# A change to a kernel

A Trainium2 kernel in raw Bass. Each change is traced through the code before it is run; then its result is given, and at the end why.

## The inputs

From the reference program:

~~~python
D_MODEL = 1024
BATCH = 1
SEQ = 512
DEPTH = 1
N_MEM = 256
D_MIX = D_MODEL
POOL_WIDTH = D_MIX // 2
POOL_WINDOWS = (2, 4, 8, 16)
POOL_GROUPS = len(POOL_WINDOWS)
POOL_GROUP_DIM = POOL_WIDTH // POOL_GROUPS
SGU_WIDTH = D_MIX - POOL_WIDTH
SGU_HEADS = 4
SGU_HEAD_DIM = SGU_WIDTH // SGU_HEADS
CHUNK = 128
D_IN_PROJ = POOL_WIDTH + 2 * SGU_WIDTH
XATTN_HEADS = 4
XATTN_HEAD_DIM = D_MODEL // XATTN_HEADS
D_FF = 2816
CONV_WIDTH = 3
EPS = 1e-6
ATTN_HEADS = 8
HEAD_DIM = 64
ATTN_WIDTH = ATTN_HEADS * HEAD_DIM
CONV_WIDTH_2 = D_MODEL - ATTN_WIDTH
CONV_KERNEL = 31
FFN_KERNEL = 3
BLOCK_Q = 128
IN_WIDTH = 3 * ATTN_WIDTH + 2 * CONV_WIDTH_2
_drawn_inputs = setup_inputs
def setup_inputs(seed=0):
    out = dict(first_inputs(seed))
    for name, value in second_inputs(seed + 1).items():
        if name != "x":
            out[name + "_2"] = value
    return out
def setup_inputs(seed=0):
    import zlib
    import numpy as np
    out = dict(_drawn_inputs(seed))
    spreads = {}
    factors = {'sgu_g': 3.735,
     'sgu_b': 2.856,
     'norm_xattn_g': 8.0,
     'mem_norm_g': 7.955,
     'conv_b': 4.377,
     'norm1_g_2': 5.606,
     'q_norm_g_2': 8.0,
     'k_norm_g_2': 8.0,
     'conv_dw_b_2': 8.0,
     'conv_ln_g_2': 24.484,
     'conv_ln_b_2': 47.431,
     'norm2_g_2': 5.4,
     'ffn_dw_b_2': 31.167,
     'norm_ffn_g': 3.893}
    for name, (base, spread) in spreads.items():
        noise = np.random.default_rng([zlib.crc32(name.encode()), seed]).standard_normal(out[name].shape)
        drawn = base * np.exp(spread * noise) if base else spread * noise
        out[name] = __import__('jax').numpy.asarray(drawn.astype(out[name].dtype))
    for name, factor in factors.items():
        out[name] = (out[name] * factor).astype(out[name].dtype)
    return out
~~~

## The kernel

This version passes the check below. Parts that the changes do not touch are left out, as marked.

~~~python
from contextlib import ExitStack
import concourse.bass as bass
import numpy as np
from concourse import mybir
F32 = mybir.dt.float32
F32R = mybir.dt.float32r
ACT = mybir.ActivationFunctionType
ALU = mybir.AluOpType
AX = mybir.AxisListType
P = 128
D = 1024
DT = D // P
SEQ = 512
ST = SEQ // P
MEM = 256
MT = MEM // P
FF = 2816
FT = FF // P
# ... lines 19 to 23 left out
HD = 64
TAPS = 31
# ... lines 26 to 28 left out
AUX = 4
# ... lines 30 to 42 left out
X_SCORES = (6, 4)
X_VALUES = 2
# ... lines 45 to 57 left out
QK = V2 + 4
# ... lines 59 to 61 left out
USE_LAG = 4
# ... lines 63 to 72 left out
NORM_MIX, NORM_MEM, NORM_XATTN, NORM_FFN, NORM_ONE, NORM_FINAL, NORM_TWO = range(7)
# ... lines 74 to 97 left out
def build(nc, a_mem, a_x, a_cols, a_mats, a_corr, a_w, a_out):
    ctx = ExitStack()
    with ctx:
        def sb(name, shape, dt=F32):
            return ctx.enter_context(nc.sbuf_tensor(name, shape, dt))
        def sem(name):
            return ctx.enter_context(nc.semaphore(name))
# ... lines 105 to 138 left out
        def x_value_part(half, hd, m, d):
            at = (hd % 2) * 2 * P + d * P
            return half[:, 4 + 2 * (hd // 2) + m, at:at + P]
# ... lines 142 to 145 left out
        q2 = units(0, 4).rearrange("p (m t) -> p m t", t=SEQ)
        k2 = units(4, 4).rearrange("p (m t) -> p m t", t=SEQ)
# ... lines 148 to 153 left out
        cols = sb("cols", [P, N_COLS])
        corr = sb("corr", [P, 4, PAD])
        gain_12 = sb("gain_12", [P, DT])
        square_12 = sb("square_12", [P, DT])
        ident = sb("ident", [P, P])
        ones = sb("ones", [P, 1])
        pair_ones = sb("pair_ones", [P, P])
        eps_q = sb("eps_q", [P, 1])
        eps_one = sb("eps_one", [P, 1])
        minus_half = sb("minus_half", [P, 8])
        mask_incl = sb("mask_incl", [P, P])
        far_below = sb("far_below", [P, P])
        ident_r = sb("ident_r", [P, P], F32R)
        far_below_r = sb("far_below_r", [P, P], F32R)
        neg_ones = sb("neg_ones", [P, P])
        with nc.sbuf_tensor("squares", [P, 5 * SEQ], F32) as squares:
            pass
        squares_r = sb("squares_r", [P, 5 * SEQ], F32R)
        k1_hi = squares_r[:, 0:4 * SEQ].rearrange("p (m t) -> p m t", t=MEM)
        k1_lo = rounded_units(0, 4).rearrange("p (m t) -> p m t", t=MEM)
        stick_last = squares[:, 2 * SEQ:2 * SEQ + STICK]
        sq = squares[:, 0:2 * SEQ].rearrange("p (a t) -> p a t", t=SEQ)
        ssq = squares[:, 2 * SEQ:4 * SEQ].rearrange("p (a t) -> p a t", t=SEQ)
# ... lines 177 to 182 stand in the diff
        tiny = sb("tiny", [P, 4, 8])
        top = sb("top", [P, XH, ST])
        rsum = sb("rsum", [P, XH, ST])
        ps = ctx.enter_context(nc.psum_tensor("ps", [P, 8, SEQ], F32))
        def col(name, k):
            return cols[:, bass.ds(COLS[name] + k, 1)]
        loaded_mem0, loaded_mem1 = sem("loaded_mem0"), sem("loaded_mem1")
        loaded_x = [sem(f"loaded_x{i}") for i in range(5)]
        loaded_first, first_hi, loaded_gains = sem("loaded_first"), sem("first_hi"), sem("loaded_gains")
        loaded_cols, loaded_mats = sem("loaded_cols"), sem("loaded_mats")
        w_loaded = [sem(f"w_loaded{s}") for s in range(RING)]
        w_hi_ready, w_lo_half, w_lo_ready = sem("w_hi_ready"), sem("w_lo_half"), sem("w_lo_ready")
        blocks_done, banks_freed = sem("blocks_done"), sem("banks_freed")
        consts0, consts, rounded, gain_ready = sem("consts0"), sem("consts"), sem("rounded"), sem("gain_ready")
        vstep = sem("vstep")
        tile_hi, tile_lo = sem("tile_hi"), sem("tile_lo")
        sq_ready, sq_added, sq_weighted = sem("sq_ready"), sem("sq_added"), sem("sq_weighted")
        summed, copied = sem("summed"), sem("copied")
        sums_ready, var_ready, rcol_ready = sem("sums_ready"), sem("var_ready"), sem("rcol_ready")
        spread_ready, spread_copied = sem("spread_ready"), sem("spread_copied")
        y_hi_ready, y_lo_ready = sem("y_hi_ready"), sem("y_lo_ready")
        v_scaled, v_gelu, v_var, v_rstd, v_shift, v_centred, vn_ready = (
            sem(n) for n in ("v_scaled", "v_gelu", "v_var", "v_rstd", "v_shift", "v_centred", "vn_ready"))
        u_gelu, pooled, pool_done, z_done, sgu_masked = (sem(n) for n in ("u_gelu", "pooled", "pool_done", "z_done", "sgu_masked"))
        sgu_bias_in, sgu_prod = sem("sgu_bias_in"), sem("sgu_prod")
        x_scores, x_top, x_exp, x_probs, x_turned, x_turned_hi, x_turned_lo, x_out, x_v_hi, x_v_lo = (
            sem(n) for n in ("x_scores", "x_top", "x_exp", "x_probs", "x_turned", "x_turned_hi", "x_turned_lo", "x_out", "x_v_hi",
                                 "x_v_lo"))
# ... lines 211 to 217 stand in the diff
            sem(n) for n in ("ln_sum", "ln_sums", "ln_xc", "ln_log", "ln_rstd", "ln_norm", "ln_silu"))
        v2_ready, v2_first, v2_shifted, v2_steps = (sem(n) for n in ("v2_ready", "v2_first", "v2_shifted", "v2_steps"))
        qk_square, ln_square, ln_added, ln_total_ready = (sem(n) for n in ("qk_square", "ln_square", "ln_added", "ln_total_ready"))
        final_done = sem("final_done")
        stored = sem("stored")
        TILES = ((0, 0, 512), (1, 0, 384), (2, 0, 256), (1, 384, 128))
        AT = (0, 512, 1024, 896)
        STICKS = 6
        SCANS = (3, 2, 0, 1)
        def stick_of(hd):
            n = hd % STICKS
# ... lines 229 to 234 stand in the diff
        VALUE_BANK = (6, 6, 6, 0)
        LN_BANK = 6
        OUT2_FIRST_BANK = 7
        ln_total = squares[:, 0:SEQ]
        CONV_BANK = (6, 7)
        mem_bc = final_bc[:, 0:MEM]
        def out_bank(first, m):
            return OUT2_FIRST_BANK if first + m == WOUT2 else m % RING
        def x_loaded(m):
            return loaded_x[m if m < 2 else 1 + m // 2]
# ... lines 245 to 249 left out
        def _(sp):
# ... lines 251 to 270 left out
            weights(((2 * RING, FFN1 + FFN_BLOCKS - DT, BLK), (FFN1 + FFN_BLOCKS - DT, GLU, FFN_CHUNKS[-1] * P),
                     (GLU, QK + RING, BLK)))
            for s in range(RING):
# ... lines 274 to 279 left out
                sp.wait_ge(w_lo_ready, QK + s + 1)
                sp.dma_start(w_raw[:, s, :], a_w[QK + RING + s]).then_inc(w_loaded[s], 16)
            weights(((WOUT2, BLOCKS - DT, BLK), (BLOCKS - DT, BLOCKS, FFN_CHUNKS[-1] * P)))
            last_down = ffn_plan(FFN2)[-1][3]
            for m in range(DT):
                sp.wait_ge(banks_freed, last_down + m + 1 - USE_LAG)
# ... lines 286 to 288 left out
        def _(pool):
# ... lines 290 to 294 left out
            def weights_lo_for(first, n):
                n = min(n, BLOCKS - RING - first)
                if n > 0:
                    with pool.Fori(0, n // RING) as i:
                        for s in range(RING):
                            pool.wait_ge(blocks_done, i * RING + (first + s + 1))
                            weights_lo(i * RING + (first + s + RING), s)
            def rstd(n, sizes=ST, at=0):
                pool.wait_ge(var_ready, n + 1)
                nc.gpsimd.tensor_tensor(rcol[:, n, 0:sizes], var[:, at:at + sizes], minus_half[:, 0:sizes],
                                        ALU.pow).then_inc(rcol_ready, 1)
            for t, value in ((ident, 0.0), (ones, 1.0), (pair_ones, 1.0), (minus_half, -0.5), (mask_incl, 1.0),
                             (far_below, 0.0), (neg_ones, -1.0),
                             (eps_q, HD * EPS), (eps_one, EPS)):
                nc.gpsimd.memset(t[:], value).then_inc(consts0, 1)
            pool.wait_ge(consts0, 9)
# ... lines 311 to 314 left out
            select(pair_ones[:, 0:HD], ALU.is_ge, 0.0, HD - 1, 0, -1)
            select(pair_ones[:, HD:P], ALU.is_ge, 0.0, -HD, 0, 1)
# ... lines 317 to 321 left out
            def weights_lo_next(b):
                pool.wait_ge(blocks_done, b + 1)
# ... lines 324 to 331 left out
            nc.gpsimd.tensor_tensor(tiny[:, 0, 0:ST], tiny[:, 1, 0:ST], minus_half[:, 0:ST], ALU.pow).then_inc(v_rstd, 1)
# ... lines 333 to 339 left out
            rstd(NORM_ONE)
            rstd(NORM_FINAL, at=ST)
            for b in range(GLU, V2 + 4):
                weights_lo_next(b)
                if b == GLU:
                    nc.gpsimd.memset(v2_before[0:1, 0, :], 0.0).then_inc(v2_first, 1)
                if b < V2 and (b - GLU) % 2 == 0:
                    i = (b - GLU) // 2
                    pool.wait_ge(glu_sig, i + 1)
                    nc.gpsimd.tensor_tensor(k2[:, i, :], k2[:, i, :], rstd_bc[:], ALU.mult).then_inc(glu_gate, 1)
                m = b - GLU - 3
                if m == 0:
# ... lines 352 to 358 stand in the diff
            for i in range(1, 4):
                pool.wait_ge(ln_sum, (2 if i == 1 else 4) * (TAPS - 1))
                if i > 1:
                    pool.wait_ge(ln_added, i - 1)
                nc.gpsimd.tensor_tensor(ln_total, conv[:, 0, :] if i == 1 else ln_total, conv[:, i, :],
                                        ALU.add).then_inc(ln_added if i < 3 else ln_total_ready, 1)
            weights_lo_for(WOUT2, FFN2 - WOUT2)
            rstd(NORM_TWO)
            weights_lo_for(FFN2, FFN_BLOCKS)
        @block.scalar
        def _(act):
            act.dma_start(cols[:, 0:GAINS], a_cols[:, 0:GAINS]).then_inc(loaded_gains, 16)
            def weights_hi(b, s, use):
                if b >= RING:
                    act.wait_ge(blocks_done, b + 1 - RING)
                act.wait_ge(w_loaded[s], 16 * (use + 1))
                nc.scalar.activation(w_hi[:, s, :], w_raw[:, s, :], ACT.Copy).then_inc(w_hi_ready, 1)
# ... lines 376 to 379 left out
            def weights_hi_loop(i, first, s):
                act.wait_ge(blocks_done, i * RING + (first + s + 1))
                act.wait_ge(w_loaded[s], i * 16 + 16 * (first // RING + 2))
                nc.scalar.activation(w_hi[:, s, :], w_raw[:, s, :], ACT.Copy).then_inc(w_hi_ready, 1)
# ... lines 384 to 389 left out
            def square(src, gain, n):
                if n >= 2:
                    act.wait_ge(sq_added, n - 1)
                nc.scalar.activation(sq[:, n % 2, 0:src.shape[1]], src, ACT.Square, scale=gain).then_inc(sq_ready, 1)
            def split_gain(dst, src, gain):
                nc.scalar.activation(dst, src, ACT.Copy, scale=gain).then_inc(tile_hi, 1)
            def residual(first, norm, gain):
                for m in range(DT):
                    new = ps[:, out_bank(first, m), :]
                    act.wait_ge(summed, R0[norm] + m + 1)
                    nc.scalar.activation(h[:, m, :], new, ACT.Copy).then_inc(copied, 1)
# ... lines 401 to 404 left out
            def ffn(first, both):
# ... lines 406 to 409 left out
                for first_b, n, pair0, down in ffn_plan(first):
                    with act.Fori(0, n // 2) as i:
                        for j in range(2):
                            s, pair = 2 * j, i * 2 + (pair0 + j)
                            for v in range(2 if both else 1):
                                act.wait_ge(f_scaled, pair * 2 + (s0 + v + 1))
                                nc.scalar.activation(acc[:, s + v, :], ps[:, s + v, :], ACT.Identity,
                                                     scale=col(w, pair + (2 * n_w + v * FT)),
                                                     bias=col(b, pair + v * FT)).then_inc(f_base, 1)
                            weights_hi_loop(i, first_b, s)
                            act.wait_ge(banks_freed, i * RING + (first_b + s + 1 - USE_LAG))
                            nc.scalar.activation(acc[:, s, :], acc[:, s, :], ACT.Silu).then_inc(f_silu, 1)
                            act.wait_ge(f_prod, pair + (f0 + 1))
                            nc.scalar.activation(y_hi[:, bass.ds(i * 2 + j, 1), :].rearrange("p a t -> p (a t)"),
                                                 prod[:, j, :], ACT.Copy).then_inc(y_hi_ready, 1)
# ... lines 425 to 433 left out
            nc.scalar.activation(w_hi[:, 0, 0:SEQ], w_raw[:, 0, 0:SEQ], ACT.Copy).then_inc(first_hi, 1)
# ... lines 435 to 437 left out
            nc.scalar.activation(w_hi[:, 0, SEQ:BLK], w_raw[:, 0, SEQ:BLK], ACT.Copy).then_inc(w_hi_ready, 1)
# ... lines 439 to 460 left out
            for b in range(4, INU[0]):
                weights_hi_for(b)
                if b == 6:
                    act.wait_ge(v_shift, 1)
                    for t in range(ST):
                        nc.scalar.activation(vtok[:, t, :], vtok[:, t, :], ACT.Identity, scale=tiny[:, 0, t:t + 1],
                                             bias=tiny[:, 2, t:t + 1]).then_inc(v_centred, 1)
            for t in range(4):
# ... lines 469 to 471 left out
                if t == 0:
                    for g in range(4):
                        act.wait_ge(pool_done, g + 1)
                        nc.scalar.activation(y_hi[:, g, :], ps[:, AUX + g, :], ACT.Copy,
                                             scale=col("pool_scale", g)).then_inc(y_hi_ready, 1)
# ... lines 477 to 480 left out
            for g in range(4):
                act.wait_ge(sgu_prod, g + 1)
                nc.scalar.activation(y_hi[:, 4 + g, :], u[:, g, :], ACT.Copy).then_inc(y_hi_ready, 1)
# ... lines 484 to 492 left out
            def x_values_hi(pair):
                act.wait_ge(blocks_done, WQ)
                for m in range(MT):
                    nc.scalar.activation(y_hi[:, 4 + 2 * pair + m, :], v1[:, m, pair * SEQ:(pair + 1) * SEQ],
                                         ACT.Copy).then_inc(x_v_hi, 1)
            def x_keys_hi():
                act.wait_ge(sums_ready, NORM_XATTN + 1)
                for n in range(4):
                    nc.scalar.activation(squares_r[:, n * SEQ:(n + 1) * SEQ], units(n, 1), ACT.Copy).then_inc(x_k_hi, 1)
            def x_query_hi(m):
                act.wait_ge(x_q_scaled, m + 1)
                nc.scalar.activation(q1_hi[:, m, :], ps[:, m if m < 4 else m % 2, :], ACT.Copy).then_inc(x_q_hi, 1)
            def x_turn_hi(hd):
                if hd % 2:
                    act.wait_ge(x_out, 2 * hd)
                for m in range(MT):
                    act.wait_ge(x_turned, 2 * hd + m + 1)
                    nc.scalar.activation(x_probs_t(0, hd, m), ps[:, X_VALUES + m, :], ACT.Copy).then_inc(x_turned_hi, 1)
            def x_result(hd):
                for d in range(2):
                    act.wait_ge(x_out, 2 * hd + (2 if hd % 2 else d + 1))
                    nc.scalar.activation(y_hi[:, 2 * hd + d, :], ps[:, X_VALUES + d, :], ACT.Copy).then_inc(y_hi_ready, 1)
# ... lines 515 to 539 left out
            residual(WO, NORM_FFN, lambda m: col("norm_ffn_g", m))
            ffn(FFN1, True)
            act.wait_ge(gain_ready, 2)
            residual(ffn_plan(FFN1)[-1][3], NORM_ONE, lambda m: gain_12[:, m:m + 1])
            nc.scalar.preload_act_table_set("sigmoid_and_others")
            for i in range(4):
                weights_hi_for(GLU + 2 * i)
                act.wait_ge(banks_freed, GLU + 2 * i + 1 - USE_LAG)
                nc.scalar.activation(k2[:, i, :], k2[:, i, :], ACT.Sigmoid).then_inc(glu_sig, 1)
                weights_hi_for(GLU + 2 * i + 1)
                act.wait_ge(banks_freed, GLU + 2 * i + 2 - USE_LAG)
                nc.scalar.activation(conv_acc(i), conv_in[:, i, :], ACT.Identity,
                                     scale=col("conv_dw_w_2", (TAPS - 1) * 4 + i),
                                     bias=col("conv_dw_b_2", i)).then_inc(conv_init, 1)
            for b in range(V2, QK):
                weights_hi_for(b)
            act.wait_ge(rcol_ready, NORM_ONE + 1)
            act.wait_ge(blocks_done, V2 + 4)
            for t in range(ST):
                nc.scalar.activation(v2[:, t, :], ps[:, t, :], ACT.Copy, scale=rcol[:, NORM_ONE, t:t + 1]).then_inc(v2_ready, 1)
            nc.scalar.preload_act_table_set("natural_log_exp_and_others")
            def s_parts_of(hd):
                act.wait_ge(s_z, hd + 1)
                if hd == 4:
# ... lines 564 to 580 stand in the diff
                nc.scalar.activation(conv[:, i, :], conv_acc(i), ACT.Copy).then_inc(conv_moved, 1)
            def qk_squares_of(t):
                act.wait_ge(banks_freed, QK + t + 1 - USE_LAG)
                if t >= 2:
                    act.wait_ge(qk_sums, t - 1)
                nc.scalar.activation(sq[:, t % 2, :], (q2, k2)[t % 2][:, t // 2, :], ACT.Square).then_inc(qk_square, 1)
            def s_weights(hd):
                act.wait_ge(s_turned, hd + 1)
                nc.scalar.activation(stick_of(hd), z_of(hd), ACT.Copy).then_inc(s_att, 1)
            def pair_values_hi(j):
                act.wait_ge(s_out, j + 1)
                nc.scalar.activation(y_hi[:, j, :], ps[:, VALUE_BANK[j], :], ACT.Copy).then_inc(y_hi_ready, 1)
            LOGS, SIGMOIDS = "natural_log_exp_and_others", "sigmoid_and_others"
            def ln_squares(first, n):
                for i in range(first, first + n):
# ... lines 596 to 631 stand in the diff
            weights_hi_for(QK + 5)
            qk_squares_of(6)
# ... lines 634 to 645 stand in the diff
            s_weights(6)
            ln_squares(0, 2)
            s_weights(7)
            ln_squares(2, 2)
            table(LOGS)
            pair_values_hi(3)
            act.wait_ge(ln_sums, 2)
            mean_square = ps[:, LN_BANK, :]
            nc.scalar.activation(mean_square, mean_square, ACT.Ln, scale=-1.0 / SEQ, bias=eps_one[:]).then_inc(ln_log, 1)
            act.wait_ge(ln_log, 1)
            nc.scalar.activation(mean_square, mean_square, ACT.Exp, scale=-0.5).then_inc(ln_rstd, 1)
            nc.scalar.preload_act_table_set("silu_and_others")
            for i in range(4):
                act.wait_ge(ln_norm, i + 1)
                nc.scalar.activation(conv[:, i, :], conv[:, i, :], ACT.Silu, scale=col("conv_ln_g_2", i),
                                     bias=col("conv_ln_b_2", i)).then_inc(ln_silu, 1)
                act.wait_ge(ln_silu, i + 1)
                nc.scalar.activation(y_hi[:, 4 + i, :], conv[:, i, :], ACT.Copy).then_inc(y_hi_ready, 1)
            residual(WOUT2, NORM_TWO, lambda m: col("norm2_g_2", m))
            ffn(FFN2, False)
        @block.vector
        def _(dve):
            own = Count()
            def multiply_by_rstd(out, b, bank, width=SEQ, by=rstd_bc):
                dve.wait_ge(blocks_done, b + 1)
                return nc.vector.tensor_tensor(out, ps[:, bank, 0:width], by[:, 0:width], ALU.mult)
            def add_squares(n, which, first, width=SEQ):
                dve.wait_ge(sq_ready, n + 1)
                dst = ssq[:, which, 0:width]
                if first:
                    nc.vector.tensor_copy(dst, sq[:, n % 2, 0:width]).then_inc(sq_added, 1)
                else:
                    dve.wait_ge(sq_added, n)
                    nc.vector.tensor_tensor(dst, dst, sq[:, n % 2, 0:width], ALU.add).then_inc(sq_added, 1)
            def add_squares_in_bank(n, bank, which, m, width=SEQ):
                dve.wait_ge(sq_ready, n + 1)
                total, square_in = ps[:, bank, 0:width], sq[:, n % 2, 0:width]
# ... lines 683 to 685 left out
                else:
                    dve.wait_ge(sq_added, n)
                    nc.vector.tensor_tensor(out, total, square_in, ALU.add).then_inc(sq_added, 1)
            def split_gain_lo(n, dst, src, gain, hi, done=tile_lo):
                dve.wait_ge(tile_hi, n + 1)
                nc.vector.scalar_tensor_tensor(out=dst, in0=src, scalar=gain, in1=hi.bitcast(F32), op0=ALU.mult,
                                               op1=ALU.subtract).then_inc(done, 1)
            def split_lo(dst, src, hi, n):
                dve.wait_ge(y_hi_ready, n + 1)
                nc.vector.tensor_tensor(dst, src, hi.bitcast(F32), ALU.subtract).then_inc(y_lo_ready, 1)
            def variance(n, count, sizes=ST):
                dve.wait_ge(sums_ready, n + 1 if n <= NORM_ONE else n)
                nc.vector.tensor_scalar(var[:, 0:sizes], ps[:, AUX, 0:sizes], 1.0 / count, EPS * EPS if n == NORM_ONE else EPS,
                                        ALU.mult, ALU.add).then_inc(var_ready, 1)
            def copy_spread(dst, n):
                dve.wait_ge(spread_ready, n + 1)
                nc.vector.tensor_copy(dst, ps[:, AUX + 1, 0:dst.shape[1]]).then_inc(spread_copied, 1)
# ... lines 703 to 705 left out
            def residual_squares(norm, m):
# ... lines 707 to 710 left out
                for kind in kinds:
# ... lines 712 to 714 left out
                    if m == 0:
                        nc.vector.tensor_scalar(out, square_in, weight, None, ALU.mult).then_inc(done, 1)
                    else:
                        dve.wait_ge(done, m if kind != kinds[-1] else n)
                        nc.vector.scalar_tensor_tensor(out=out, in0=square_in, scalar=weight, in1=total, op0=ALU.mult,
                                                       op1=ALU.add).then_inc(done, 1)
            def residual(first, norm, gain):
                for m in range(DT):
                    new = ps[:, out_bank(first, m), :]
                    dve.wait_ge(blocks_done, first + m + 1)
                    if norm == NORM_TWO:
                        nc.vector.scalar_tensor_tensor(out=new, in0=h[:, m, :], scalar=col("final_norm_g", m), in1=new,
                                                       op0=ALU.mult, op1=ALU.add).then_inc(summed, 1)
# ... lines 728 to 824 left out
            def pool_windows(g):
                dve.wait_ge(banks_freed, INP_FREED[g])
                src, step, at = pp[:, g, :], 1, 0
                while step < POOL_WINDOWS[g]:
                    dst = win[:, at, :]
# ... lines 830 to 832 left out
                    src, step, at = dst, 2 * step, 1 - at
# ... lines 834 to 931 left out
            def x_query(m):
                bank = m if m < 4 else m % 2
                multiply_by_rstd(ps[:, bank, :], WQ + m, bank).then_inc(x_q_scaled, 1)
            def x_query_lo(m):
                dve.wait_ge(x_q_hi, m + 1)
                nc.vector.tensor_tensor(q1_lo[:, m, :], ps[:, m if m < 4 else m % 2, :], q1_hi[:, m, :].bitcast(F32),
                                        ALU.subtract).then_inc(banks_freed, 1)
# ... lines 939 to 973 left out
            residual(WO, NORM_FFN, lambda m: col("norm_ffn_g", m))
# ... lines 975 to 977 left out
            residual(ffn_plan(FFN1)[-1][3], NORM_ONE, lambda m: gain_12[:, m:m + 1])
            variance(NORM_ONE, D)
            nc.vector.tensor_scalar(var[:, ST:2 * ST], ps[:, AUX, ST:2 * ST], 1.0 / D, EPS, ALU.mult, ALU.add).then_inc(var_ready, 1)
            spread(NORM_ONE)
# ... lines 982 to 987 left out
            def conv_taps(n):
                for _ in range(n):
# ... lines 990 to 994 left out
                    nc.vector.scalar_tensor_tensor(out=conv_acc(i)[:, j:], in0=conv_in[:, i, 0:SEQ - j],
                                                   scalar=col("conv_dw_w_2", (TAPS - 1 - j) * 4 + i),
                                                   in1=conv_acc(i)[:, j:], op0=ALU.mult, op1=ALU.add).then_inc(ln_sum, 1)
                    last_tap[i] = taps_done.tick()
            for i in range(4):
                bank = (2 * i + 1) % RING
                multiply_by_rstd(k2[:, i, :], GLU + 2 * i, (2 * i) % RING).then_inc(banks_freed, 1)
                if i == 1:
                    final_rstd()
                conv_taps((0, 4, 5, 5)[i])
                dve.wait_ge(blocks_done, GLU + 2 * i + 2)
# ... lines 1006 to 1026 stand in the diff
                    nc.vector.scalar_tensor_tensor(out=conv[:, i, :], in0=ps[:, LN_BANK, :], scalar=1.0 / SEQ, in1=conv[:, i, :],
                                                   op0=ALU.mult, op1=ALU.add).then_inc(ln_xc, 1)
            def ln_apply():
                dve.wait_ge(ln_rstd, 1)
                for i in range(4):
                    nc.vector.tensor_tensor(conv[:, i, :], ps[:, LN_BANK, :], conv[:, i, :], ALU.mult).then_inc(ln_norm, 1)
            def ln_square_total():
                for i in range(1, 4):
                    dve.wait_ge(ln_square, i + 1)
                    if i > 1:
                        dve.wait_ge(ln_added, i + 1)
                    nc.vector.tensor_tensor(ln_total, conv_in[:, 0, :] if i == 1 else ln_total, conv_in[:, i, :],
                                            ALU.add).then_inc(ln_added if i < 3 else ln_total_ready, 1)
            def value_steps():
                dve.wait_ge(v2_shifted, 48)
                for t in range(ST):
# ... lines 1043 to 1048 stand in the diff
            qk_input(0)
# ... lines 1050 to 1066 stand in the diff
            conv_taps(3)
# ... lines 1068 to 1076 stand in the diff
            qk_input(6)
# ... lines 1078 to 1085 stand in the diff
            s_scan(6)
            pair_values_lo(2)
            s_scan(7)
            ln_centre()
            ln_square_total()
            assert not tap_order
            pair_values_lo(3)
            ln_apply()
            for i in range(4):
                split_lo(y_lo[:, 4 + i, :], conv[:, i, :], y_hi[:, 4 + i, :], Y_MIX2 + 4 + i)
            dve.wait_ge(final_done, DT)
            residual(WOUT2, NORM_TWO, lambda m: col("norm2_g_2", m))
# ... lines 1098 to 1101 left out
            for m in range(DT):
                dve.wait_ge(blocks_done, down + m + 1)
                nc.vector.tensor_tensor(h[:, m, :], ps[:, m % RING, :], h[:, m, :], ALU.add).then_inc(banks_freed, 1)
        @block.tensor
        def _(pe):
# ... lines 1107 to 1110 left out
            def features(b, use, s, x, kt=8, width=SEQ, ready=None, bank=None, behind=RING, order=None,
                         begin=True, end=True, freed=0):
                bank = s if bank is None else bank
# ... lines 1114 to 1116 left out
                if freed:
                    pe.wait_ge(banks_freed, freed)
                elif begin and behind and (not isinstance(use, int) or use >= RING):
                    pe.wait_ge(banks_freed, use + 1 - behind)
                for n, k in enumerate(order):
# ... lines 1122 to 1125 left out
                    c = slice(k * P, (k + 1) * P)
                    mm = three(ps[:, bank, 0:width], (w_hi[:, s, c], w_lo[:, s, c]),
                               (x[0][:, k, 0:width], x[1][:, k, 0:width]), begin and n == 0, end and n == len(order) - 1)
                if end:
                    mm.then_inc(blocks_done, 1)
            def tokens_part(b, part, x, nt, bank0):
                s = b % RING
                for kk in range(2):
# ... lines 1134 to 1138 left out
                    for t in range(nt):
                        tok = slice(t * P, (t + 1) * P)
                        mm = three(ps[:, bank0 + t, :], (x[0][:, k, tok], x[1][:, k, tok]), (w_hi[:, s, c], w_lo[:, s, c]),
                                   k == 0, k == DT - 1)
                mm.then_inc(blocks_done, 1)
            def tokens(first, use, x, nt, bank0, ready=None):
                for s in range(4):
                    for kk in range(2):
# ... lines 1147 to 1151 left out
                        for t in range(nt):
                            tok = slice(t * P, (t + 1) * P)
                            out = ps[:, bank0 + t, :]
                            if k == 0:
                                pe.wait_ge(banks_freed, use + 1 - RING + t)
                            pe.matmul(out, x[0][:, k, tok], w_hi[:, s, c], start=k == 0, stop=False)
                            pe.matmul(out, x[1][:, k, tok], w_hi[:, s, c], start=False, stop=False)
                            mm = pe.matmul(out, x[0][:, k, tok], w_lo[:, s, c], start=False, stop=k == DT - 1)
                    mm.then_inc(blocks_done, 1)
            def square_sums(added, sizes=ST, which=(0,)):
                pe.wait_ge(sq_added, added)
                for i, w in enumerate(which):
                    for t in range(sizes):
                        mm = pe.matmul(ps[:, AUX, i * ST + t:i * ST + t + 1], ssq[:, w, t * P:(t + 1) * P], ones[:],
                                       start=True, stop=True)
                mm.then_inc(sums_ready, 1)
            def spread_rstd(n, sizes=ST):
# ... lines 1169 to 1171 left out
                for t in range(sizes):
                    mm = pe.transpose(ps[:, AUX + 1, t * P:(t + 1) * P], rcol[:, n, t:t + 1].broadcast_to([P, P]), ident[:])
# ... lines 1174 to 1224 left out
            for hd in range(4):
                pe.wait_ge(y_lo_ready, Y_MIX + hd + 1)
                for c in range(ST):
                    mm = pe.matmul(ps[:, AUX + hd, c * P:(c + 1) * P], vtok[:, c, hd * P:(hd + 1) * P], sgu_w[:, hd, :],
# ... lines 1229 to 1244 left out
            def x_scores_of(hd):
# ... lines 1246 to 1250 left out
                for t in range(ST):
                    for d in range(2):
                        tok, m = slice(t * P, (t + 1) * P), 2 * hd + d
                        mm = three(ps[:, X_SCORES[hd % 2] + t // 2, (t % 2) * MEM:(t % 2 + 1) * MEM],
# ... lines 1255 to 1257 left out
            def x_turn(hd):
# ... lines 1259 to 1263 left out
                for m in range(MT):
                    for t in range(ST):
                        mm = pe.transpose(ps[:, X_VALUES + m, t * P:(t + 1) * P], probs[:, hd % 2, t, m * P:(m + 1) * P], ident[:])
                    mm.then_inc(x_turned, 1)
            def x_values(hd):
# ... lines 1269 to 1271 left out
                for d in range(2):
                    for m in range(MT):
                        mm = three(ps[:, X_VALUES + d, :], (x_value_part(y_hi, hd, m, d), x_value_part(y_lo, hd, m, d)),
                                   (x_probs_t(0, hd, m), x_probs_t(1, hd, m)), m == 0, m == MT - 1)
                    mm.then_inc(x_out, 1)
# ... lines 1277 to 1312 left out
            for m in range(2, DT):
                features(WO + m, WO + m - USE_LAG, m % RING, yy)
            def ffn(first, norm, y0, before):
                for first_b, n, pair0, down in ffn_plan(first):
                    start = 0
                    if pair0 == 0:
                        start = 1
                        for s in range(RING):
                            features(first_b + s, first_b + s - USE_LAG, s, xg, ready=residual_ready(before) if s == 0 else None)
# ... lines 1322 to 1325 left out
                    with pe.Fori(start, n // 2) as i:
                        for s in range(RING):
                            features(i * RING + (first_b + s), i * RING + (first_b + s - USE_LAG), s, xg)
                    for ks in (range(n - 2), range(n - 2, n)):
                        for s in range(3):
                            features(down + s, down + s - USE_LAG, s, yy, ready=y_ready(y0 + pair0), order=ks,
                                     begin=ks[0] == 0, end=ks[0] != 0)
                    for s in range(3, RING):
                        features(down + s, down + s - USE_LAG, s, yy, kt=n)
                    with pe.Fori(1, DT // RING) as i:
                        for s in range(RING):
                            features(i * RING + (down + s), i * RING + (down + s - USE_LAG), s, yy, kt=n)
            ffn(FFN1, NORM_FFN, Y_F1, WO)
            features(GLU, GLU - USE_LAG, 0, xg, ready=residual_ready(ffn_plan(FFN1)[-1][3]))
            square_sums(SQ0[NORM_ONE] + 8, which=(0, 1))
            features(GLU + 1, GLU + 1 - USE_LAG, 1, xg)
            spread_rstd(NORM_ONE)
            features(GLU + 2, GLU + 2 - USE_LAG, 2, xg)
            spread_rstd(NORM_FINAL)
            for b in range(GLU + 3, V2):
                features(b, b - USE_LAG, b % RING, xg)
# ... lines 1347 to 1353 stand in the diff
                        pe.wait_ge(banks_freed, V2 - USE_LAG)
                    elif t < 4:
                        pe.wait_ge(conv_moved, 2)
# ... lines 1357 to 1369 stand in the diff
                for t in (3, 2, 0, 1):
                    bank, at, n = TILES[ST - 1 - t]
                    for hd in heads:
                        r = slice(HD * (hd % 2), HD * (hd % 2) + HD)
                        pe.matmul(ps[:, 3 * (hd % 2) + bank, at:at + n], q2[r, j, t * P:(t + 1) * P],
                                  k2[r, j, 0:n], start=t != 0, stop=False, skip_group_check=True)
                for hd in heads:
                    bank = 3 * (hd % 2)
                    pe.matmul(ps[:, bank, 3 * P:], ident_r[:], far_below_r[:], start=False, stop=False, skip_group_check=True)
                    pe.matmul(ps[:, bank + 1, 2 * P:].rearrange("p (a t) -> p a t", t=P), ident_r[:],
                              far_below_r[:].rearrange("p (a t) -> p a t", a=1).broadcast_to([P, 2, P]), start=False, stop=False,
                              skip_group_check=True)
                    pe.matmul(ps[:, bank + 2, P:2 * P], ident_r[:], far_below_r[:], start=False, stop=False,
                              skip_group_check=True).then_inc(s_z, 1)
            def s_turn(hd):
                def turn(t, key):
                    bank, at, _ = TILES[ST - 1 - t]
                    src = bank * SEQ + at + key * P
                    to = AT[key] + (t - key) * P
                    return pe.transpose(z_of(hd)[:, to:to + P], stick_of(hd)[:, src:src + P], ident[:])
# ... lines 1390 to 1396 left out
                turn(3, 1)
                turn(3, 3)
                pe.wait_ge(s_summed, ST * hd + 4)
                turn(1, 0)
                turn(1, 1)
                turn(2, 2)
                mm = turn(3, 2)
                mm.then_inc(s_turned, 1)
            def pair_values(j):
# ... lines 1406 to 1412 stand in the diff
                    for hd in (2 * j, 2 * j + 1):
                        r = slice(HD * (hd % 2), HD * (hd % 2) + HD)
                        pe.wait_ge(s_att, hd + 1)
                        mm = pe.matmul(ps[r, VALUE_BANK[j], tile * P:], v2[:, tile, hd * HD:(hd + 1) * HD],
                                       stick_of(hd)[:, AT[tile]:AT[tile] + TILES[tile][2]], start=tile == 0, stop=tile == ST - 1,
                                       skip_group_check=True)
                mm.then_inc(s_out, 1)
            def ln_channel_sums(n):
                pe.wait_ge(ln_total_ready, n + 1)
                pe.wait_ge(*((y_lo_ready, Y_MIX2 + 3), (ln_xc, 4))[n])
                pe.matmul(ps[:, LN_BANK, :], neg_ones[:], ln_total, start=True, stop=True).then_inc(ln_sums, 1)
            def output2(m, ks, begin=False, end=False):
                features(WOUT2 + m, WOUT2 + m - USE_LAG, m % RING, yy, ready=y_ready(Y_MIX2), order=ks, begin=begin, end=end,
                         bank=out_bank(WOUT2, m))
# ... lines 1427 to 1518 left out
    for at, blocks in ((INV, _token_blocks(w_in[:, 1024:1536])), (INP, _feature_blocks(w_in[:, 0:512])),
                       (MEMK, _feature_blocks(g["wk"])), (INU, _feature_blocks(w_in[:, 512:1024])),
                       (MEMV[0], _token_blocks(g["wv"][:, 0:512])), (MEMV[1], _token_blocks(g["wv"][:, 512:1024]))):
# ... lines 1522 to 1545 left out
~~~

## The check

Each version is built for the chip and then run in the instruction-level simulator with its race detector on. The run must end, and the outputs must be finite and agree with the reference within bounds. A version can fail by a data race, a semaphore race, a deadlock, NaN or inf, wrong values, a read of memory that it has not written, or a refusal by the build. The simulator fills memory that was never written with NaN and refuses most reads of bytes that still belong to an earlier tile. The race detector takes semaphore waits and drains, with what follows from them, as order. Queue order serves between TensorE's matmuls and transposes, except in the row-tile case below; on another engine it does not order a compute instruction's write after an earlier compute instruction's read, whatever the distance. It also counts as data races, when nothing orders them, two engines on one PSUM bank and 32-partition quadrant, reads included; two matmuls from different row tiles of one tiling mode into one bank and quadrant; and two Pool instructions in which different Q7 cores both read or both write the same 16 partitions, the cores being counted from each operand's start partition. A wait on an engine's compute instruction covers its earlier compute instructions. Most reads of SBUF or PSUM bytes last written under another tensor's name are refused, padding included.

## Change 1, to the kernel above

~~~diff
--- before.py
+++ after.py
@@ -177,6 +177,8 @@
         rstd_bc = sb("rstd_bc", [P, SEQ])
         final_bc = sb("final_bc", [P, SEQ])
         var = sb("var", [P, 8])
+        q_var, key_gain = sb("q_var", [P, ST]), sb("key_gain", [P, 1])
+        q_total, q_scale, q_minus = (sb(n, [P, 4, 2 * ST]) for n in ("q_total", "q_scale", "q_minus"))
         rcol = sb("rcol", [P, 8, ST])
         bn = sb("bn", [P, ST, 6])
         bna = sb("bna", [P, ST, 2])
@@ -211,7 +213,8 @@
         x_k_hi, x_k_lo, x_q_scaled, x_q_hi = (sem(n) for n in ("x_k_hi", "x_k_lo", "x_q_scaled", "x_q_hi"))
         f_scaled, f_base, f_silu, f_prod = (sem(n) for n in ("f_scaled", "f_base", "f_silu", "f_prod"))
         glu_sig, glu_gate, conv_init, conv_moved = sem("glu_sig"), sem("glu_gate"), sem("conv_init"), sem("conv_moved")
-        qk_sums, qk_log, qk_rstd, qk_ready = (sem(n) for n in ("qk_sums", "qk_log", "qk_rstd", "qk_ready"))
+        qk_sums, k_log, k_rstd, k_ready = (sem(n) for n in ("qk_sums", "k_log", "k_rstd", "k_ready"))
+        q_setup, q_totals, q_scaled, q_negated = (sem(n) for n in ("q_setup", "q_totals", "q_scaled", "q_negated"))
         s_z, s_parts, s_summed, s_turned, s_att, s_out = (
             sem(n) for n in ("s_z", "s_parts", "s_summed", "s_turned", "s_att", "s_out"))
         ln_sum, ln_sums, ln_xc, ln_log, ln_rstd, ln_norm, ln_silu = (
@@ -229,6 +232,9 @@
             return stick_slab[:, n, :] if n < 3 else stick_last if n == 3 else y_free[:, n - 4, 4 * SEQ:4 * SEQ + STICK]
         def backwards(ap):
             return bass.AP(ap.tensor, ap.offset + ap.shape[1] - 1, [ap.ap[0], (-1, ap.shape[1])])
+        def tile_at(t):
+            bank, at, n = TILES[ST - 1 - t]
+            return slice(bank * SEQ + at, bank * SEQ + at + n)
         def z_of(hd):
             return ps[:, 3 * (hd % 2):3 * (hd % 2) + 3, :].rearrange("p a t -> p (a t)")[:, 0:STICK]
         QK_BANK = (4, 5, 6, 7, 6, 7, 6, 7)
@@ -352,7 +358,12 @@
                     pool.wait_ge(spread_copied, NORM_FINAL + 1)
                 if 0 <= m < DT:
                     nc.gpsimd.tensor_tensor(h[:, m, :], h[:, m, :], final_bc[:], ALU.mult).then_inc(final_done, 1)
+            def q_rstd(j):
+                pool.wait_ge(q_totals, j + 1)
+                nc.gpsimd.tensor_tensor(q_scale[:, j, :], q_total[:, j, :], minus_half[:], ALU.pow).then_inc(q_scaled, 1)
             for b in range(QK, WOUT2):
+                if b in (QK, QK + 1, QK + 3, QK + 6):
+                    q_rstd((QK, QK + 1, QK + 3, QK + 6).index(b))
                 weights_lo_next(b)
             pool.wait_ge(conv_moved, 2)
             pool.wait_ge(qk_sums, 8)
@@ -564,17 +575,25 @@
                     act.wait_ge(v2_steps, ST)
                 if hd >= STICKS:
                     act.wait_ge(s_out, (hd - STICKS) // 2 + 1)
-                nc.scalar.activation(stick_of(hd), z_of(hd), ACT.Sigmoid, scale=-1.0).then_inc(s_parts, 1)
-                nc.scalar.activation(z_of(hd), z_of(hd), ACT.Sigmoid).then_inc(s_parts, 1)
+                act.wait_ge(q_scaled, hd // 2 + 1)
+                act.wait_ge(q_negated, hd // 2 + 1)
+                for t in SCANS:
+                    c, scale = tile_at(t), slice(2 * t + hd % 2, 2 * t + hd % 2 + 1)
+                    nc.scalar.activation(stick_of(hd)[:, c], z_of(hd)[:, c], ACT.Sigmoid,
+                                         scale=q_minus[:, hd // 2, scale]).then_inc(s_parts, 1)
+                    nc.scalar.activation(z_of(hd)[:, c], z_of(hd)[:, c], ACT.Sigmoid,
+                                         scale=q_scale[:, hd // 2, scale]).then_inc(s_parts, 1)
+            def q_negate(j):
+                act.wait_ge(q_scaled, j + 1)
+                nc.scalar.activation(q_minus[:, j, :], q_scale[:, j, :], ACT.Copy, scale=-1.0).then_inc(q_negated, 1)
             def table(name):
                 nc.scalar.preload_act_table_set(name)
-            def qk_rstd_of(t):
-                r = ps[:, QK_BANK[t], :]
-                act.wait_ge(qk_sums, t + 1)
-                nc.scalar.activation(r, r, ACT.Ln, scale=1.0 if t % 2 == 0 else 1.0 / HD,
-                                     bias=(eps_q, eps_one)[t % 2][:]).then_inc(qk_log, 1)
-                act.wait_ge(qk_log, t + 1)
-                nc.scalar.activation(r, r, ACT.Exp, scale=-0.5).then_inc(qk_rstd, 1)
+            def k_rstd_of(j):
+                r = ps[:, QK_BANK[2 * j + 1], :]
+                act.wait_ge(qk_sums, 2 * j + 2)
+                nc.scalar.activation(r, r, ACT.Ln, scale=1.0 / HD, bias=eps_one[:]).then_inc(k_log, 1)
+                act.wait_ge(k_log, j + 1)
+                nc.scalar.activation(r, r, ACT.Exp, scale=-0.5).then_inc(k_rstd, 1)
             act.wait_ge(consts0, 9)
             act.wait_ge(ln_sum, 2 * (TAPS - 1))
             for i in range(2):
@@ -596,36 +615,36 @@
                     act.wait_ge(ln_xc, i + 1)
                     nc.scalar.activation(conv_in[:, i, :], conv[:, i, :], ACT.Square).then_inc(ln_square, 1)
             qk_squares_of(0)
-            qk_rstd_of(0)
             qk_squares_of(1)
             weights_hi_for(QK)
-            qk_rstd_of(1)
+            k_rstd_of(0)
             qk_squares_of(2)
             table(SIGMOIDS)
+            q_negate(0)
             s_parts_of(0)
             s_parts_of(1)
             table(LOGS)
-            qk_rstd_of(2)
             weights_hi_for(QK + 1)
             s_weights(0)
             qk_squares_of(3)
-            qk_rstd_of(3)
+            k_rstd_of(1)
             s_weights(1)
             weights_hi_for(QK + 2)
             table(SIGMOIDS)
             qk_squares_of(4)
+            q_negate(1)
             s_parts_of(2)
             s_parts_of(3)
             table(LOGS)
             weights_hi_for(QK + 3)
-            qk_rstd_of(4)
             qk_squares_of(5)
             weights_hi_for(QK + 4)
             s_weights(2)
-            qk_rstd_of(5)
+            k_rstd_of(2)
             s_weights(3)
             pair_values_hi(0)
             table(SIGMOIDS)
+            q_negate(2)
             s_parts_of(4)
             s_parts_of(5)
             table(LOGS)
@@ -634,12 +653,12 @@
             weights_hi_for(QK + 6)
             weights_hi_for(QK + 7)
             qk_squares_of(7)
-            qk_rstd_of(6)
-            qk_rstd_of(7)
+            k_rstd_of(3)
             s_weights(4)
             s_weights(5)
             table(SIGMOIDS)
             pair_values_hi(1)
+            q_negate(3)
             s_parts_of(6)
             s_parts_of(7)
             pair_values_hi(2)
@@ -1006,21 +1025,30 @@
                 dve.wait_ge(glu_gate, i + 1)
                 nc.vector.tensor_tensor(conv_in[:, i, :], ps[:, bank, :], k2[:, i, :], ALU.mult).then_inc(banks_freed, 1)
                 conv_taps((3, 5, 5, 42)[i])
-            def qk_apply(t):
-                dst = (q2, k2)[t % 2][:, t // 2, :]
-                dve.wait_ge(qk_rstd, t + 1)
-                nc.vector.scalar_tensor_tensor(out=dst, in0=dst, scalar=col(("q_norm_g_2", "k_norm_g_2")[t % 2], 0),
-                                               in1=ps[:, QK_BANK[t], :], op0=ALU.mult, op1=ALU.mult).then_inc(qk_ready, 1)
+            def k_apply(j):
+                dst = k2[:, j, :]
+                dve.wait_ge(k_rstd, j + 1)
+                nc.vector.scalar_tensor_tensor(out=dst, in0=dst, scalar=key_gain[:], in1=ps[:, QK_BANK[2 * j + 1], :],
+                                               op0=ALU.mult, op1=ALU.mult).then_inc(k_ready, 1)
+            def q_sum(j):
+                dve.wait_ge(qk_sums, 2 * j + 1)
+                nc.vector.tensor_tensor(q_total[:, j, :].rearrange("p (t h) -> p t h", h=2),
+                                        ps[:, QK_BANK[2 * j], 0:2 * ST].rearrange("p (t h) -> p t h", h=2),
+                                        q_var[:].rearrange("p (t h) -> p t h", h=1).broadcast_to([P, ST, 2]),
+                                        ALU.add).then_inc(q_totals, 1)
             def s_scan(hd):
-                dve.wait_ge(s_parts, 2 * hd + 2)
-                for t in SCANS:
-                    bank, at, n = TILES[ST - 1 - t]
-                    c = slice(bank * SEQ + at, bank * SEQ + at + n)
+                for n, t in enumerate(SCANS):
+                    dve.wait_ge(s_parts, 2 * ST * hd + 2 * n + 2)
+                    c = tile_at(t)
                     stick = backwards(stick_of(hd)[:, c])
                     nc.vector.tensor_tensor_scan(stick, stick, backwards(z_of(hd)[:, c]), 0.0, ALU.mult,
                                                  ALU.add).then_inc(s_summed, 1)
             def qk_input(t):
-                multiply_by_rstd((q2, k2)[t % 2][:, t // 2, :], QK + t, QK_BANK[t]).then_inc(banks_freed, 1)
+                if t % 2:
+                    multiply_by_rstd(k2[:, t // 2, :], QK + t, QK_BANK[t]).then_inc(banks_freed, 1)
+                else:
+                    dve.wait_ge(blocks_done, QK + t + 1)
+                    nc.vector.tensor_copy(q2[:, t // 2, :], ps[:, QK_BANK[t], :]).then_inc(banks_freed, 1)
             def ln_centre():
                 dve.wait_ge(ln_sums, 1)
                 for i in range(4):
@@ -1043,6 +1071,11 @@
                     nc.vector.tensor_tensor(v2[:, t, :], v2[:, t, :], v2_before[:, t, :], ALU.subtract).then_inc(v2_steps, 1)
             def pair_values_lo(j):
                 split_lo(y_lo[:, j, :], ps[:, VALUE_BANK[j], :], y_hi[:, j, :], Y_MIX2 + j)
+            dve.wait_ge(consts0, 9)
+            dve.wait_ge(var_ready, NORM_ONE + 1)
+            nc.vector.tensor_scalar(q_var[:], var[:, 0:ST], eps_q[:], None, ALU.mult).then_inc(q_setup, 1)
+            nc.vector.tensor_tensor(key_gain[:], col("q_norm_g_2", 0), col("k_norm_g_2", 0), ALU.mult).then_inc(q_setup, 1)
+            dve.wait_ge(q_setup, 2)
             dve.wait_ge(v2_ready, ST)
             for t in range(ST):
                 nc.vector.memset(tiny[:, 3, t:t + 1], 0.0).then_inc(banks_freed, 1)
@@ -1050,17 +1083,17 @@
             conv_taps(5)
             qk_input(1)
             conv_taps(3)
-            qk_apply(0)
-            qk_apply(1)
+            q_sum(0)
+            k_apply(0)
             conv_taps(1)
             qk_input(2)
             conv_taps(9)
             s_scan(0)
-            qk_apply(2)
+            q_sum(1)
             qk_input(3)
             s_scan(1)
             conv_taps(5)
-            qk_apply(3)
+            k_apply(1)
             conv_taps(1)
             qk_input(4)
             value_steps()
@@ -1068,9 +1101,9 @@
             s_scan(2)
             qk_input(5)
             s_scan(3)
-            qk_apply(4)
+            q_sum(2)
             conv_taps(1)
-            qk_apply(5)
+            k_apply(2)
             conv_taps(3)
             pair_values_lo(0)
             conv_taps(11)
@@ -1078,8 +1111,8 @@
             s_scan(4)
             qk_input(7)
             s_scan(5)
-            qk_apply(6)
-            qk_apply(7)
+            q_sum(3)
+            k_apply(3)
             conv_taps(5)
             pair_values_lo(1)
             conv_taps(len(tap_order))
@@ -1347,7 +1380,13 @@
             tokens(V2, V2 - USE_LAG, xg, ST, 0)
             def qk_sum(t):
                 pe.wait_ge(qk_square, t + 1)
-                pe.matmul(ps[:, QK_BANK[t], :], pair_ones[:], sq[:, t % 2, :], start=True, stop=True).then_inc(qk_sums, 1)
+                if t % 2:
+                    mm = pe.matmul(ps[:, QK_BANK[t], :], pair_ones[:], sq[:, 1, :], start=True, stop=True)
+                else:
+                    for n in range(ST):
+                        mm = pe.matmul(ps[:, QK_BANK[t], 2 * n:2 * n + 2], sq[:, 0, n * P:(n + 1) * P], pair_ones[:, 0:P:HD],
+                                       start=True, stop=True)
+                mm.then_inc(qk_sums, 1)
             def qk_block(t, ks=range(DT)):
                 if ks[0] == 0:
                     if t < 2:
@@ -1357,13 +1396,14 @@
                     elif t == 6:
                         pe.wait_ge(y_lo_ready, Y_MIX2 + 1)
                     else:
-                        pe.wait_ge(qk_ready, t - 1)
+                        pe.wait_ge(*{4: (q_totals, 2), 5: (k_ready, 2), 7: (k_ready, 3)}[t])
                 features(QK + t, 0, t % RING, xg, bank=QK_BANK[t], behind=0, order=ks, begin=ks[0] == 0, end=ks[-1] == DT - 1)
             def pair_scores(j):
                 heads = (2 * j, 2 * j + 1)
-                pe.wait_ge(qk_ready, 2 * j + 2)
+                pe.wait_ge(banks_freed, QK + 2 * j + 1 - USE_LAG)
+                pe.wait_ge(k_ready, j + 1)
                 if j == 0:
-                    pe.wait_ge(banks_freed, QK - USE_LAG)
+                    pe.wait_ge(q_totals, 1)
                     pe.wait_ge(rounded, 2)
                 if j >= 1:
                     pe.wait_ge(s_att, 2 * j)
@@ -1406,7 +1446,7 @@
                 if j == 0:
                     pe.wait_ge(v2_steps, ST)
                 if j < 2:
-                    pe.wait_ge(qk_ready, 5 + 2 * j)
+                    pe.wait_ge(q_totals, 3 + j)
                 if j == 2:
                     pe.wait_ge(y_lo_ready, Y_MIX2 + 2)
                 for tile in range(ST):
~~~

### Trace

1. The diff, hunk by hunk.
- Buffers: `q_var` [P,4], `key_gain` [P,1], and `q_total`, `q_scale`, `q_minus` [P,4,8], all F32 SBUF; about 404 bytes a partition.
- Semaphores: `qk_log/qk_rstd/qk_ready` become `k_log/k_rstd/k_ready`; `q_setup`, `q_totals`, `q_scaled`, `q_negated` are new.
- `tile_at(t)` gives the column slice of score tile t.
- Pool: `q_rstd(j)` before blocks QK, QK+1, QK+3, QK+6.
- Scalar: `s_parts_of` splits into four tiles with per-partition scales; `q_negate` is new; `k_rstd_of` handles keys only.
- Vector: `k_apply`, `q_sum`, a per-tile wait in `s_scan`, and a plain copy of q in `qk_input`; set-up of `q_var` and `key_gain`; schedule edits.
- Tensor: `qk_sum` of a query makes four two-column matmuls; the waits of `qk_block`, `pair_scores` and `pair_values` change.

2. Is the algebra right? The old q was q_raw·r, scaled by rsqrt(sum(q_raw²)·r² + HD·EPS). With var = 1/r², this equals q_raw·rsqrt(sum(q_raw²) + HD·EPS·var). `q_var` is `var[:, 0:ST]` times `eps_q`, and `q_rstd` raises the total to -0.5. Both gains are per channel, so their product on k gives the same dot product. The score matmul has q as stationary operand, so queries are the output partitions and a [P,1] scale fits. The mask value is added before the scale, and the value of `far_below` is in left-out lines, so its strength after scaling cannot be checked. The scale is positive, so the sign holds.

3. Do the indices of the query sums agree? `sq[:, 0, n*P:(n+1)*P]` against `pair_ones[:, 0:P:HD]` takes columns 0 and 64. The two selects leave ones in rows 0–63 of the first half and 64–127 of the second. Column 2n+h is therefore head h of token tile n. `q_sum` views it as (t h) and adds `q_var` broadcast over h. `s_parts_of` reads column `2 * t + hd % 2`. All agree. Each of the four matmuls is a whole group with disjoint columns, so the bank-wide clearing of bits by the first matmul, as the Trainium skill's PSUM page gives it, loses nothing.

4. Who writes the new operands first? `q_var` follows `consts0` 9 and `var_ready` 5, and `q_setup` 2 is waited before use. `q_total` is published by `q_totals` to Pool, `q_scale` by `q_scaled` to scalar, `q_minus` by `q_negated`, waited with `hd // 2 + 1`. No unwritten read appears. The Pool pow works on SBUF [P,8] with `minus_half` [P,8], which is legal. The scalar scales are [P,1] F32.

5. Are the reused banks of q and k still guarded? `QK_BANK` is (4,5,6,7,6,7,6,7). Block 4 overwrites bank 6 of block 2 after `q_totals` 2; block 5 overwrites bank 7 of block 3 after `k_ready` 2; block 7 overwrites that of block 5 after `k_ready` 3. `pair_values(0)` waits for `q_totals` 3 and `pair_values(1)` for 4, the sums of blocks 4 and 6. `pair_scores(0)` waits for `k_ready` 1 and `q_totals` 1, clearing banks 5 and 4, and `banks_freed` QK+1-USE_LAG covers the copy of q. `sq` slots are held by `act.wait_ge(qk_sums, t - 1)`; `qk_sums` still counts one per t. Closed by these waits.

6. Can Pool block the chain? `q_rstd(0)` needs block QK, before any lo weights for QK+4. `q_rstd(1)`, at QK+1, needs block QK+2; `q_rstd(2)`, at QK+3, needs QK+4; `q_rstd(3)`, at QK+6, needs `q_sum(3)`, which stands after `qk_input(7)`. If, as the names suggest, `weights_lo_next(b)` makes block b+4, those for QK+4 and QK+7 come at b=QK and b=QK+3, earlier each time. On scalar, `q_negate(2)` needs `q_scaled` 3, and its hi conversions through `weights_hi_for(QK+4)` stand ahead. No cycle is found; the body of `weights_lo_next` is partly left out.

7. The split of `s_parts_of` and `s_scan`, run for hd = 0. `z_of(0)` is PSUM banks 0, 1, 2. `SCANS` is (3,2,0,1), and `TILES[ST - 1 - t]` gives:
- n=0, t=3: bank 0, columns 0–511; scalar raises `s_parts` to 1, 2.
- n=1, t=2: bank 1, columns 0–383; 3, 4.
- n=2, t=0: bank 1, columns 384–511; 5, 6.
- n=3, t=1: bank 2, columns 0–255; 7, 8.

The vector engine waits `2 * ST * hd + 2 * n + 2`, that is 2, 4, 6, 8. Each value covers the data of its own tile. For hd = 7 the base is 56 and the waits are 58 to 64; eight heads of eight increments make 64, so the counts agree.

8. Is bank 1 shared by two engines at once? The scan of t=2 starts at `s_parts` 4 and reads `backwards(z_of(hd)[:, c])`, PSUM bank 1, all 128 partitions. Scalar's next instructions, for t=0, read `z_of(hd)[:, c]` and then write it, also in bank 1, columns 384–511, all partitions. Does any wait separate them? Inside the loop `for t in SCANS:` scalar has none; its waits on `q_scaled` and `q_negated` stand before the loop. Nothing there looks at `s_summed`, which the scan raises. The scan waits for 4, and increments 5 and 6 belong to the t=0 pair, so it is not after them either. The two are unordered in both directions.

9. Do disjoint columns help? The Trainium skill's PSUM page says two engines on one bank and quadrant collide even on disjoint columns, reads included, and that the chip does not arbitrate. The check counts this as a data race. The removed line `dve.wait_ge(s_parts, 2 * hd + 2)` had held every scan behind both whole-head activations, so scalar had left all three banks before the first scan. The finer wait drops that. For heads 1, 3, 5 and 7 the same happens in bank 4.

10. The other tile pairs: the scan of t=3 (bank 0) overlaps t=2 (bank 1), a different bank; the scan of t=0 (bank 1) overlaps t=1 (bank 2), also different. Only the t=2 scan against the t=0 activations meets. Reading then overwriting z within one tile remains on one engine and is no cross-engine bank conflict.

11. Weighing: values, counts, first writes and bank reuse close, and the mask magnitude stays unseen. The bank 1 conflict rests on printed lines alone, recurs in later heads, first at head 0, and has no ordering on any schedule. Any value error would show only at the end. The forecast is a data race: vector scan of tile 2 against scalar's sigmoids of tile 0 in one PSUM bank.

Verdict before the run: it fails with a data race (chance of passing: 4 in 100).

### Result

The version failed with a data race.

~~~text
PsumBankConflict: PSUM bank conflict (core 0): DVE READ(ps) and the earlier Activation WRITE(ps) both use PSUM bank 1, partitions 0-31, and nothing orders them: the earlier instruction is Activation instruction #426 and engine DVE is only synchronized with Activation instructions through #424.
Prior Instruction I-1814 : ACT Activation out=[dt.float32@ps_set+896:[[4096, 128], [1, 128]]] in=[dt.float32@ps_set+896:[[4096, 128], [1, 128]], 0, dt.float32@q_scale_set:[[32, 128], [1, 1]], 0] func=ActivationFunctionType.Sigmoid  update:S[s_parts]++1
Current Instruction I-3797 : DVE TensorScalarPtr wait:S[s_parts]>=4 out=[dt.float32@slab_set+11135:[[14336, 128], [-1, 384]]] in=[dt.float32@slab_set+11135:[[14336, 128], [-1, 384]], 0, dt.float32@ps_set+895:[[4096, 128], [-1, 384]]] op0=AluOpType.mult reverse0=False op1=AluOpType.add reverse1=False apply_transpose=False is_tensor_scalar_addr=False is_scalar_tensor_tensor=True is_tensor_tensor_scan=True negate_second_output=False  update:S[s_summed]++1
~~~

## Trying a fix

Steps 7 to 9 found this fault. I-3797 is head 0's scan of tile 2, waiting for `s_parts` 4, through Activation #424; #426, I-1814, is tile 0's in-place sigmoid at bank 1's column 384, increment 6. That scan is to wait for 6, in every head.

~~~diff
--- before.py
+++ after.py
@@ -1039,5 +1039,5 @@
             def s_scan(hd):
                 for n, t in enumerate(SCANS):
-                    dve.wait_ge(s_parts, 2 * ST * hd + 2 * n + 2)
+                    dve.wait_ge(s_parts, 2 * ST * hd + (2, 6, 6, 8)[n])
                     c = tile_at(t)
                     stick = backwards(stick_of(hd)[:, c])
~~~

Both activation pairs in the shared bank now precede either of its scans, for banks 1 and 4 alike. The other scans keep their waits, and scalar waits for no scan inside the loop, so no cycle is added. Increments 7 and 8 follow the counted six on one engine. The remaining risk is a hidden fault: left-out waits of `s_turn`, or values if the unseen mask is too weak after scaling. Chance of passing: 80 in 100.

The patched version passed the check.

The run confirms that waiting for 6 closes the bank conflict, that no other fault was behind it in the simulator, and that the forecast's risks did not appear; the patched version was not run on a chip. The patch cures the fault and gives up only the overlap of tile 2's scan with tile 0's two activations. The finer waits for tiles 3 and 0 stay, and one line serves all heads.

## Why change 1 failed

The deciding rule is in the stated check: two engines on one bank and quadrant must be ordered, reads and disjoint columns included. Before the change, the wait for `2 * hd + 2` held every scan behind both whole-head activations.

On a chip, results would be at risk whenever the accesses overlap. The Trainium skill's PSUM page measures ScalarE and VectorE collisions on disjoint columns as errors, with mostly wrong data for the readers, while a write that collides only with a read landed intact.

The trace in hindsight. The forecast was right. Step 8 decided it, with the bank map of step 7 and the rule of step 9, and all three hold. Step 2 left the size of `far_below` open, and step 6 guessed from names that `weights_lo_next(b)` makes block b+4. The patched version differs from the failing one only in the wait, so its pass settles the outcome of both for the simulator: the values stay within the bounds under the scaled mask, and the run ends without a deadlock.

To carry over. When one semaphore wait over a whole PSUM region is split into finer waits per tile, map each tile to its bank and quadrants, and check that every access of the producing engine to that bank and those quadrants, not merely to that tile's columns, is ordered before or after the consumer's.
